# A change to a kernel

A Trainium2 kernel in Tile. Each change is traced through the code before it is run; then its result is given, and at the end why.

## The inputs

From the reference program:

~~~python
D_MODEL = 1024
BATCH = 1
SEQ = 1024
DEPTH = 2
N_MIXERS = 2
RMS_EPS = 1e-6
ROPE_THETA = 10000.0
Q_BLOCK = 128
MAX_POS_OFFSET = 4096
DA_HEADS = 8
DA_QK_DIM = 64
DA_V_DIM = 2 * DA_QK_DIM
DA_WIDTH = DA_HEADS * DA_V_DIM
MLA_HEADS = 8
MLA_Q_LORA = 384
MLA_KV_LORA = 256
MLA_NOPE = 128
MLA_ROPE = 64
MLA_V = 128
MLA_WIDTH = MLA_HEADS * MLA_V
MLA_IN = MLA_Q_LORA + MLA_KV_LORA + MLA_ROPE + MLA_WIDTH
kernel_name = "hybrid_diffattn_mla_adaln_encoder"
_drawn_inputs = setup_inputs
def setup_inputs(seed: int = 0) -> dict:
    key = jax.random.key(seed)
    ks = jax.random.split(key, 24)
    f32 = jnp.float32
    nrm = lambda k, shape, fan_in: jax.random.normal(k, shape, f32) * (fan_in ** -0.5)
    gain = lambda k, n: 1.0 + 0.02 * jax.random.normal(k, (n,), f32)
    D = D_MODEL
    x = jax.random.normal(ks[0], (BATCH, SEQ, D), f32)
    c = jax.random.normal(ks[1], (BATCH, D), f32)
    offs = jax.random.randint(ks[2], (BATCH, 1), 0, MAX_POS_OFFSET, dtype=jnp.int32)
    positions = offs + jnp.arange(SEQ, dtype=jnp.int32)[None, :]
    return {
        "x": x,
        "c": c,
        "positions": positions,
        "ada_w0": nrm(ks[3], (D, 3 * D), D),
        "ada_b0": 0.02 * jax.random.normal(ks[4], (3 * D,), f32),
        "norm_g0": gain(ks[5], D),
        "w_in0": nrm(ks[6], (D, 4 * DA_WIDTH), D),
        "lam_q1": 0.1 * jax.random.normal(ks[7], (DA_QK_DIM,), f32),
        "lam_k1": 0.1 * jax.random.normal(ks[8], (DA_QK_DIM,), f32),
        "lam_q2": 0.1 * jax.random.normal(ks[9], (DA_QK_DIM,), f32),
        "lam_k2": 0.1 * jax.random.normal(ks[10], (DA_QK_DIM,), f32),
        "subln_g": gain(ks[11], DA_V_DIM),
        "w_out0": nrm(ks[12], (DA_WIDTH, D), DA_WIDTH),
        "ada_w1": nrm(ks[13], (D, 3 * D), D),
        "ada_b1": 0.02 * jax.random.normal(ks[14], (3 * D,), f32),
        "norm_g1": gain(ks[15], D),
        "w_in1": nrm(ks[16], (D, MLA_IN), D),
        "q_a_norm_g": gain(ks[17], MLA_Q_LORA),
        "w_q_b": nrm(ks[18], (MLA_Q_LORA, MLA_HEADS * (MLA_NOPE + MLA_ROPE)), MLA_Q_LORA),
        "kv_a_norm_g": gain(ks[19], MLA_KV_LORA),
        "w_kv_b": nrm(ks[20], (MLA_KV_LORA, MLA_HEADS * (MLA_NOPE + MLA_V)), MLA_KV_LORA),
        "w_out1": nrm(ks[21], (MLA_WIDTH, D), MLA_WIDTH),
        "final_norm_g": gain(ks[22], D),
    }
def setup_inputs(seed=0):
    import zlib
    import numpy as np
    out = dict(_drawn_inputs(seed))
    spreads = {}
    factors = {'ada_b0': 2.765,
     'norm_g0': 6.017,
     'lam_q1': 200.0,
     'lam_k1': 64.0,
     'lam_q2': 8.0,
     'lam_k2': 8.0,
     'subln_g': 6.983,
     'ada_b1': 4.924,
     'norm_g1': 8.0,
     'q_a_norm_g': 8.0,
     'kv_a_norm_g': 8.0,
     'final_norm_g': 19.962}
    for name, (base, spread) in spreads.items():
        noise = np.random.default_rng([zlib.crc32(name.encode()), seed]).standard_normal(out[name].shape)
        drawn = base * np.exp(spread * noise) if base else spread * noise
        out[name] = __import__('jax').numpy.asarray(drawn.astype(out[name].dtype))
    for name, factor in factors.items():
        out[name] = (out[name] * factor).astype(out[name].dtype)
    return out
~~~

## The kernel

This version passes the check below. Parts that the changes do not touch are left out, as marked.

~~~python
import math
from contextlib import ExitStack, nullcontext
import numpy as np
import concourse.bass as bass
import concourse.tile as tile
from concourse import mybir
from concourse._compat import with_exitstack
from concourse.masks import make_identity
F32 = mybir.dt.float32
F32R = mybir.dt.float32r
I32 = mybir.dt.int32
BF16 = mybir.dt.bfloat16
# ... lines 13 to 16 left out
DRAM = bass.MemoryType.DRAM
P = 128
D = 1024
T = 1024
NT = T // P
KT = D // P
HF = 512
NH = 8
# ... lines 25 to 27 left out
_W = [("norm_g0", KT), ("ada_bsh0", KT), ("ada_bsc0", KT), ("norm_g1", KT), ("ada_bsh1", KT),
      ("ada_bsc1", KT), ("subln_g", 1), ("q_a_norm_g", 3), ("kv_a_norm_g", 2), ("inv", 1), ("ada_bg0", KT), ("ada_bg1", KT)]
VEC, NVEC = {}, 0
for _n, _c in _W:
    VEC[_n] = (NVEC, _c)
# ... lines 33 to 39 stand in the diff
V_LATE = 6
MODS = (2, 2, 2, 2, 0, 0, 0, 0)
MODS_K = 4
V1_AT = (3, 3)
NORM_AT = 5
PRE0 = (0, 0, 0, 0, 1, 2, 2, 3, 2, 2, 2)
# ... lines 46 to 53 stand in the diff
WV1 = 3
ADA_B = 4
X1_AT = 6
# ... lines 57 to 69 left out
SC0 = 64 ** -0.5
SC1 = 192 ** -0.5
def f32v(ap):
    return ap.bitcast(F32)
@with_exitstack
def trunk(ctx: ExitStack, tc: tile.TileContext, A, out):
    nc = tc.nc
    SP, PE, V, S, G = nc.sync, nc.tensor, nc.vector, nc.scalar, nc.gpsimd
    def pool(stack, name, bufs=1, side="left", space=None):
        kw = dict(name=name, bufs=bufs, reuse_waits="tile")
        if space is not None:
            kw["space"] = space
            if space == DRAM:
                kw.pop("reuse_waits")
        else:
            kw["side"] = side
        return stack.enter_context(tc.tile_pool(**kw))
# ... lines 87 to 107 left out
                return psa.tile([P, HF], F32, name=name, tag="acc", bufs=2)
            tag = "accx"
        return ps.tile(shape or [P, HF], F32, name=name, tag=tag, bufs=NB[tag])
    dr = pool(ctx, "dr", bufs=1, space=DRAM)
    padr = pool(ctx, "padr", side="right")
    padr.tile([P, PADR], F32, name="padr")
    wst = pool(ctx, "wst", side="right")
    vS = [[dr.tile([4, 2, P, 2, 4, P], F32, name=f"vS{l}_{f}") for f in range(2)] for l in range(2)]
    oF = [dr.tile([NH, 2, P, HF], F32, name=f"oF{l}") for l in range(2)]
    tS = [dr.tile([7, 4, P, HF], F32, name=f"tS{l}") for l in range(2)]
# ... lines 118 to 124 stand in the diff
    ones = const.tile([P, P], F32, name="ones")
    V.memset(ones, 1.0)
    cosT = const.tile([P, T], F32, name="cosT")
    sinT = const.tile([P, T], F32, name="sinT")
    vec = const.tile([P, NVEC], F32, name="vec")
    SP.dma_start(vec, A["vec"])
    def part(name):
        lo, n = VEC[name]
        return vec[:, lo : lo + n]
# ... lines 134 to 146 left out
        G.tensor_tensor(out=y, in0=w, in1=mhalf[:, :n], op=ALU.pow)
        return y
    def mm3(psum, ah, al, bh, bl, first, last, skip=False):
        PE.matmul(psum, ah, bh, start=first, stop=False, skip_group_check=skip)
        PE.matmul(psum, ah, bl, start=False, stop=False, skip_group_check=skip)
        mm3.last = PE.matmul(psum, al, bh, start=False, stop=last, skip_group_check=skip).ins
    mk = {}
    def behind(eng):
        return tc.issue_after(mk[eng]) if eng in mk else nullcontext()
    def in_turn(ins):
        return tc.keep_in_program_order(ins) if mk else ins
    def load_strip(srcs, nks, wp=None, pair_of=None):
        return split_strip(fetch_strip(srcs, nks), wp, pair_of)
    def fetch_strip(srcs, nks):
        raws = []
        for src, nk in zip(srcs, nks):
            raw = wst.tile([P, HF], F32, name="wraw", tag="wraw", bufs=2)
            fetch_strip.last = SP.dma_start(raw[:, : nk * P], src).ins
            raws.append((raw, nk))
        return raws
    def split_strip(raws, wp=None, pair_of=None):
        hi, lo = [], []
        for raw, nk in raws:
            h_, l_ = split_raw(raw, nk, wp, pair_of)
            hi += h_
            lo += l_
        return hi, lo
    def split_raw(raw, nk, wp=None, pair_of=None):
        hi, lo = [], []
# ... lines 176 to 189 left out
        load_strip.last = cp.ins
# ... lines 191 to 193 left out
        for raw, nk in raws:
# ... lines 195 to 202 left out
        acc = bank("acc", "acc")
# ... lines 204 to 209 left out
        hi, lo = w
        acc = bank("acc", "acc")
# ... lines 212 to 216 left out
    def gen_half(w, rhs, half, consume):
        hi, lo = w
        n = len(hi)
        for k in range(n):
            if k == 0:
                acc = bank("acc", "acc")
            rh, rl = rhs[k][half]
            mm3(acc, hi[k], lo[k], rh, rl, k == 0, k == n - 1)
            if k == n - 1:
                consume(acc)
            yield
    def gen_strips(items, ready):
        n = len(ready)
        raws = items[n][0]()
        for i, (_, rhs, consume) in enumerate(items):
            w = ready[i] if i < n else nxt
            nxt = ([], [])
            at = [0, 5][: len(raws)] if i >= n - 1 else []
            for half in range(2):
                for k, _ in enumerate(gen_half(w, rhs, half, lambda acc, half=half, consume=consume: consume(acc, half))):
                    if half == 1 and k in at:
                        for a, b in zip(nxt, split_raw(*raws.pop(0))):
                            a += b
                        if not raws and i + 2 < len(items):
                            raws = items[i + 2][0]()
                            at = at[: at.index(k) + 1]
                    yield
    class Side:
        def __init__(self):
            self.q = []
        def add(self, *entries):
            self.q += entries
        def tick(self):
            if self.q:
                t = self.q.pop(0)
                if t:
                    t()
        def flush(self):
            while self.q:
                self.tick()
    side = Side()
    class Stream:
        def __init__(self, gen):
            self.gen = gen
            self.count = 0
        def step(self, n):
            for _ in range(n):
                if next(self.gen, self) is self:
# ... lines 265 to 284 stand in the diff
        def rot():
            in_turn(G.tensor_mul(sw, sw, sinT[:, cs]))
            if add is G:
                in_turn(G.tensor_add(r, r, sw))
        def fin():
            if add is not G:
                with behind("V"):
# ... lines 292 to 303 stand in the diff
            S.copy(qa[64:128, 1, :], r[64:128])
        in_turn(G.tensor_sub(qb[0:64, 0, :], r[0:64], f32v(qa[0:64, 0, :])))
        in_turn(G.tensor_sub(qb[64:128, 1, :], r[64:128], f32v(qa[64:128, 1, :])))
# ... lines 307 to 314 stand in the diff
        SP.dma_start(
            vS[l][fh][:, th, :, :, tl, :].rearrange("h p l d -> p l h d"),
            f32v(v).rearrange("p l (h d) -> p l h d", h=4),
        )
    def load_v(vp, l, h):
        vt = []
        for th in range(2):
            t = vp.tile([P, 2, 4, P], F32R, name="vt", tag="vt", bufs=3)
            SP.dma_start(f32v(t), vS[l][h // 4][h % 4, th])
            vt.append(t)
# ... lines 325 to 332 left out
        mk["V"] = V.tensor_sub(ptl[kh][:, :, dst], tr, f32v(pth[kh][:, :, dst])).ins
# ... lines 334 to 340 left out
    def softmax_part(ap_, s_ps, zs, bufs=3):
# ... lines 342 to 346 left out
    def bcast_rows(sp, y, tag, bufs):
        d_ = dr.tile([HF], F32, name="bc_d", tag="bcd", bufs=4)
# ... lines 349 to 352 left out
    def t3(ap_):
        return ap_.rearrange("p (t q) -> p t q", t=4)
    def mod_load(src, mp, nb, tag="ada"):
        w = mp.tile([P, D], F32, name="ada", tag=tag, bufs=nb)
        mod_load.last = SP.dma_start(w, src).ins
        return w
    def mod_dot(w, bias, acc, c_):
        return V.tensor_tensor_reduce(out=w, in0=w, in1=c_, scale=0.5, scalar=bias, op0=ALU.mult, op1=ALU.add, accum_out=acc)
# ... lines 361 to 365 left out
        return V.scalar_tensor_tensor(out=a_[:, js], in0=a_[:, js], scalar=1.0, in1=g[:, js], op0=ALU.add, op1=ALU.mult).ins
    def mod_job(n):
        j, i = divmod(n, 2)
        _, bsh, bsc, a_, b_ = mods[1]
        bias, acc = ((bsh, b_), (bsc, a_))[i]
# ... lines 371 to 381 left out
        for j, x_ in enumerate(xs):
# ... lines 383 to 388 left out
        _, _, _, a_, b_ = mods[l]
# ... lines 390 to 397 left out
        hh, hl = dst
# ... lines 399 to 408 left out
    h0 = [[(Hp.tile([P, HF], F32R, name=f"h0h{k}_{f}"), Hp.tile([P, HF], F32R, name=f"h0l{k}_{f}")) for f in range(2)] for k in range(KT)]
    stW = ExitStack()
    wp = pool(stW, "wp0", side="right")
    st1b = ExitStack()
    p1b = pool(st1b, "p1b", side="right")
    st1 = ExitStack()
    stG = ExitStack()
    pg = pool(stG, "pg")
    p1 = pool(st1, "p1a")
# ... lines 418 to 421 left out
            x_ = [p1.tile([P, D], F32, name="xt", tag="xt", bufs=6)]
# ... lines 423 to 432 left out
        return V.tensor_tensor_reduce(out=junk[:, :n], in0=piece, in1=piece, scale=1.0, scalar=0.0, op0=ALU.mult, op1=ALU.add, accum_out=dst)
# ... lines 434 to 439 left out
        raw = p1b.tile([P, HF], F32, name="wvr", tag="wvr", bufs=2)
        SP.dma_start(raw, src)
        return raw
    def load_wv(src, eng=G):
        return split_wv(fetch_wv(src), eng)
    def split_wv(raw, eng=G):
        h_ = p1b.tile([P, HF], F32R, name="wvh", tag="wv", bufs=16)
        l_ = p1b.tile([P, HF], F32R, name="wvl", tag="wv", bufs=16)
        S.copy(h_, raw)
        split_wv.last = eng.tensor_sub(l_, raw, f32v(h_)).ins
# ... lines 450 to 453 left out
        for _ in range(n):
# ... lines 455 to 482 left out
        V.scalar_tensor_tensor(out=ang, in0=kk, scalar=-C3, in1=ang, op0=ALU.mult, op1=ALU.add)
# ... lines 484 to 498 left out
        with tc.issue_after(c_act if j in X_ACT0 else c_last):
# ... lines 500 to 530 left out
    vacc = [bank("acc", "vacc") for _ in range(4)]
    kacc = bank("acc", "kacc")
    wv0, wk0 = [], [[], []]
    def ada_pair():
        t = pg.tile([P, 2, HF], F32R, name="wq0", tag="ada", bufs=2)
        return t[:, 0, :], t[:, 1, :]
    mod_home = [lambda src: mod_load(src, p1, ADA_B)]
    mods_g = gen_mods(lambda src: mod_home[0](src), c2)
    m_last = None
    for k in range(-1, KT + SKEW):
# ... lines 541 to 587 left out
        hh, hl = h0[k0][0]
        for tt in range(4):
            c_ = slice(tt * P, (tt + 1) * P)
            PE.matmul(vacc[tt], hh[:, c_], wh, start=k0 == 0, stop=False)
            PE.matmul(vacc[tt], hh[:, c_], wl, start=False, stop=False)
        PE.matmul(kacc, wk0[0][k0], hh, start=k0 == 0, stop=False)
        PE.matmul(kacc, wk0[1][k0], hh, start=False, stop=False)
        for tt in range(4):
            PE.matmul(vacc[tt], hl[:, tt * P : (tt + 1) * P], wh, start=False, stop=k0 == KT - 1)
        PE.matmul(kacc, wk0[0][k0], hl, start=False, stop=k0 == KT - 1)
# ... lines 598 to 613 left out
    qacc = strip_half(wq0, h0, 0)
    q_mm = mm3.last
    for tt in range(4):
        store_v(0, p1b, vacc[tt], tt, 0)
    vacc = [bank("acc", "vacc") for _ in range(4)]
    for k in range(KT + SKEW1):
        if k < KT:
            if 0 < k <= MODS_K:
                next(mods_g)
            with tc.issue_after(q_split), tc.issue_after(q_mm):
                h_last = h_chunk(0, xs1, k, h0[k][1], p1, V if k in HL_V else G, k % 2 == 1)
        if k >= SKEW1:
            k0 = k - SKEW1
            hh, hl = h0[k0][1]
            for tt in range(4):
# ... lines 629 to 635 stand in the diff
        c_ = slice(tl * P, (tl + 1) * P)
# ... lines 637 to 694 stand in the diff
        S.activation(th, c_, AF.Tanh, scale=0.5)
        V.scalar_tensor_tensor(out=c_, in0=th, scalar=1.0, in1=c_, op0=ALU.add, op1=ALU.mult)
        SP.dma_start(zS[h, half], c_)
# ... lines 698 to 766 stand in the diff
        zq.append(next(zw, None))
        acc = bank("acc", "zacc")
        for k in range(4):
# ... lines 770 to 843 stand in the diff
        V.tensor_mul(lam4[:, 2 * i, :], lam4[:, 2 * i, :], lam4[:, 2 * i + 1, :])
        V.reduce_sum(lp[:, i : i + 1], lam4[:, 2 * i, :], axis=AX.X)
# ... lines 846 to 858 stand in the diff
        es = []
        qa, qb = QS[h][half]
        for c in range(2):
            s_ps = bank("sc", "s", [P, T])
            for src, fst in ((qa, True), (qb, False)):
                for kc in range(2):
                    PE.matmul(s_ps[:, kc * HF : (kc + 1) * HF], src[:, c, ql], KS[h][kc][:, c, :], start=fst, stop=not fst)
            with tc.issue_after(combined[-1]) if c == 0 and combined else nullcontext():
                es.append(softmax_part(None if c else ep, s_ps, zs[c], 1 if ep is a0a else 3))
# ... lines 868 to 871 left out
        V.tensor_scalar(z1, z1, z0, neglam[:, 0:1], op0=ALU.mult, op1=ALU.mult)
        combined.append(V.scalar_tensor_tensor(out=e0, in0=e1, scalar=z1[:, 0:1], in1=e0, op0=ALU.mult, op1=ALU.add).ins)
        return e0
    first, combined = [], []
    for tt in range(8):
        if tt == V_LATE:
            psum("ps2", sc=2, tr=1, pv=1)
            zz0 = sm.tile([P, 4], F32, name="zz")
# ... lines 880 to 893 stand in the diff
        a0b.tile([P, HF], F32, name=n, tag=n, bufs=nb)
    def finish(o, y, l, h, half, dst, ap_, dgs):
        if dst is None:
            b, rb = bcast_rows(ap_, y, "osq", 4)
            def scale():
                in_turn(G.tensor_mul(t3(o), t3(o), rb))
# ... lines 900 to 906 stand in the diff
            return
        rb = bank("z", "rb") if l else Y[1]
        for j in range(4):
            js = slice(j * P, (j + 1) * P)
            S.mul(dgs[:, js], ident, y[:, j : j + 1])
# ... lines 912 to 914 left out
    def head_out(o_, o, sq):
        S.activation(sq, o_, AF.Square, scale=1.0 / GUARD)
        S.mul(o, o_, g8[:, 0:1])
    def subln(o, sq, zz, half, h, dst):
# ... lines 919 to 922 left out
        def rest():
# ... lines 924 to 927 left out
            fin = sm.tile([P, 4], F32, name="sl_f")
# ... lines 929 to 966 left out
        prev, last = tails
# ... lines 968 to 979 left out
        prev, last = tails
# ... lines 981 to 993 left out
    def attn0(h, fills, extra=None, late=None):
        def close(half, o_, zz):
            if late and half == 1:
                ctx_["late"] = late(o_, zz)
                return
            o = a0b.tile([P, HF], F32, name="o", tag="o", bufs=2)
            sq = a0b.tile([P, HF], F32, name="osq", tag="osq", bufs=4)
            head_out(o_, o, sq)
            subln(o, sq, zz, half, h, None)
# ... lines 1003 to 1033 left out
    def gate_steps0():
# ... lines 1035 to 1037 left out
        jobs = [mod_job(n) for n in range(sum(MODS) + MODS_K, 2 * KT)]
        late = len(jobs)
# ... lines 1040 to 1057 left out
            t = pg.tile([P, D], F32, name=name, tag="ada", bufs=2)
            return t[:, :HF], t[:, HF:]
        def put(*pairs):
            for n, t in pairs:
                SP.dma_start(tS[0][n, h], t)
        for h in range(4):
# ... lines 1064 to 1076 left out
            t2 = a0c.tile([P, HF], F32, name="ot2", tag="ot2", bufs=2)
# ... lines 1078 to 1101 left out
    def combine(a11, a12, a21, a22):
        in_turn(G.tensor_add(a22, a21, a22))
        in_turn(G.tensor_sub(a21, a11, a21))
        yield
        in_turn(G.tensor_sub(a11, a22, a11))
        in_turn(G.tensor_sub(a12, a12, a11))
        yield
    stT = ExitStack()
    a0c = pool(stT, "a0c")
    gate0, slot0 = gate_steps0(), 0
    def gate_step0():
# ... lines 1113 to 1128 stand in the diff
            self.raws, self.A, self.W = {}, {}, {}
            self.kept = {n: [None] * 4 for n in range(7)}
        def fetch_a(self, n, h):
            if self.kept[n][h] is None:
                self.raws[n, h, "A"] = self.load(self.home_a(n), oF[self.l][4 * (n > 0) + h, n // 6] if n in (0, 1, 6) else sS[self.l][(1, 0, 3, 2)[n - 2], h])
        def fetch_w(self, n, h):
            self.raws[n, h, "W"] = self.load(self.home_w(n, h), tS[self.l][n, h])
        def load(self, home, src):
            ins = SP.dma_start(f32v(home[1]), src)
# ... lines 1138 to 1141 left out
        def split_a(self, n, h, eng=V):
            raw = self.kept[n][h]
            hi, lo, raw = self.raws.pop((n, h, "A")) if raw is None else (*self.home_a(n), raw)
            self.put(raw, hi, lo, eng)
            self.A[n, h] = hi, lo
        def split_w(self, n, h):
            hi, lo, raw = self.raws.pop((n, h, "W"))
            self.put(raw, hi, lo, G)
            self.W[n, h] = hi, lo
        def put(self, raw, hi, lo, eng):
            with behind("S"):
                S.copy(hi, raw)
            sub = eng.tensor_sub(lo, raw, f32v(hi))
            if eng is G:
                in_turn(sub)
                self.sub = sub.ins
        def fetch(self, n):
            for h in range(4):
                self.fetch_a(n, h)
                self.fetch_w(n, h)
# ... lines 1162 to 1167 left out
        def mm(self, n, acc, h, i, c=slice(0, HF), start=False):
# ... lines 1169 to 1218 left out
    def keep_p1(accs):
        for acc in accs:
            t = wst.tile([P, HF], F32, name="p1", tag="wraw", bufs=2)
            with behind("S"):
                S.copy(t, acc)
            p1s.append(t)
    p1s = []
    pre0 = Pre7(sv0, keep_p1)
# ... lines 1227 to 1232 stand in the diff
            sv0.fetch_w(0, 0)
        if i < Z_LAST:
            return
# ... lines 1236 to 1242 left out
        def both(n, h):
            sv.split_a(n, h, G)
            sv.split_w(n, h)
# ... lines 1246 to 1251 stand in the diff
            pw = pool(stO, "pw0", side="right")
            k0["o"] = pw.tile([P, HF], F32, name="o7")
            k0["sq"] = wst.tile([P, HF], F32, name="sq7", tag="gz", bufs=3)
# ... lines 1255 to 1286 left out
        if i == 8:
            sv.split_w(1, 3)
            a11, a12, a21, a22 = k0["pair"]
            for n, t in ((2, a11), (3, a22), (4, a12), (5, a21)):
                sv.kept[n][2] = t
        for _ in range(PRE0[i]):
# ... lines 1293 to 1296 left out
        def f():
            fin = subln(o, sq, zz, 1, NH - 1, o)
            for n, t in ((2, k0["11"]), (3, sq), (4, k0["12"]), (5, k0["21"]), (6, o)):
                sv0.kept[n][3] = t
            def g():
                fin()
                V.tensor_add(sq, k0["21"], o)
                V.tensor_sub(k0["21"], k0["11"], k0["21"])
                V.tensor_sub(k0["11"], sq, k0["11"])
                V.tensor_sub(k0["12"], k0["12"], k0["11"])
            return g
# ... lines 1308 to 1332 left out
        for tt in range(4 * g, 4 * g + 4):
# ... lines 1334 to 1338 left out
    def add0(tt, acc, f, final=False):
# ... lines 1340 to 1363 left out
        for _ in range((3, 3, 2, 0)[i]):
            next(sp)
    sv0.split_a(1, 3, G)
    for _ in combine(*k0["pair"]):
# ... lines 1368 to 1393 left out
    sp = sv0.splits(2)
    with tc.issue_after(e_last):
        for _ in sp:
# ... lines 1397 to 1403 left out
    sp = sv0.splits(3)
# ... lines 1405 to 1416 left out
    for n, rows, acc, f in ((3, 4, Z, 1), (4, 0, Z, 1), (5, 4, Y, 1), (6, 4, Y, 0)):
        sp = sv0.splits(n + 1) if n < 6 else None
# ... lines 1419 to 1450 left out
                            raw = wst.tile([P, HF], F32, name="wraw", tag=tag, bufs=nb)
# ... lines 1452 to 1472 left out
    wp = pool(stw, "wp1", side="right")
# ... lines 1474 to 1476 left out
    def rpt(name, dt=F32):
        return wp.tile([P, HF], dt, name=name, tag="rp", bufs=6)
    def kp_half(half, acc):
        cs = slice(half * HF, half * HF + HF)
        raw, sw, r = [rpt("kp_" + x_) for x_ in ("raw", "sw", "r")]
# ... lines 1482 to 1491 left out
        def put():
            V.tensor_add(r, r, raw)
            hi = sw.bitcast(F32R)
            S.copy(hi, r)
            S.copy(KP[half][0:64], r[0:64])
            V.tensor_sub(KP[half][64:128], r[64:128], sw[64:128])
# ... lines 1498 to 1501 left out
        return p4.tile([P, HF], F32, name=name, tag="zraw", bufs=6)
# ... lines 1503 to 1506 left out
        for n, d_ in ((2, t2d), (1, t1d)):
# ... lines 1508 to 1532 left out
            return [pl.tile([P, HF], F32R, name="t4" + x_, tag=tag, bufs=4) for x_ in "hl"]
# ... lines 1534 to 1552 left out
        for k, _ in enumerate(gen_half(w, h1, half, consume)):
# ... lines 1554 to 1559 left out
        sums, last = [None, None], [None, None]
        def put(i, half, acc):
            t = rpt("craw") if dst and i == 0 else lr.tile([P, HF], F32, name="craw", tag="craw", bufs=7)
            S.copy(t, acc)
            craw[i][half] = t
            if i == 0:
                sums[half] = lr.tile([P, HF], F32, name="csum", tag="csum", bufs=2)
                lm["S"] = S.activation(sums[half], acc, AF.Square).ins
            else:
                s2 = rpt("csq")
                lm["S"] = S.activation(s2, acc, AF.Square).ins
                if i < n - 1:
                    lm["V"] = V.tensor_add(sums[half], sums[half], s2).ins
                else:
                    last[half] = s2
# ... lines 1575 to 1614 left out
        for _ in gen_half(w4[1], h1, 0, put):
# ... lines 1616 to 1620 left out
        for _ in range(17):
            side.add(None, None, lambda: next(cg), None, None)
        acc = bank("acc", "acc")
# ... lines 1624 to 1630 left out
    zraw = []
    def z_fetch(p, parts):
        for m, f in parts:
            raw = p4.tile([P, HF], F32, name="zraw", tag="zraw", bufs=6)
# ... lines 1635 to 1639 left out
        for half in range(2):
            def put(acc, half=half):
                SP.dma_start(zS[h, half], silu_gate(wp, acc))
# ... lines 1643 to 1651 left out
        for _ in range(1, NH // 2):
# ... lines 1653 to 1657 left out
            s1 = p4.tile([P, HF], F32, name="zs1", tag="zraw", bufs=6)
# ... lines 1659 to 1664 left out
    zw = z_weights()
    zq = [next(zw), next(zw)]
    def product(rhs):
        hi, lo = zq.pop(0)
        zq.append(next(zw, None))
        acc = bank("acc", "zacc")
# ... lines 1671 to 1673 left out
    def z_pair(p, late=lambda i: None):
        more = p + 1 < NH // 2
        u = rpt("zu")
        S.copy(u, product(h1q(0, 0)))
        acc = product(h1q(1, 0))
# ... lines 1679 to 1717 left out
    CK, CQ = [[None, None] for _ in range(2)], [[None, None] for _ in range(3)]
# ... lines 1719 to 1825 left out
        def f(acc, half):
            hi, lo = xt2k("kn_h"), xt2k("kn_l")
            S.copy(hi, acc)
            V.tensor_sub(lo, acc, f32v(hi))
            KN.setdefault(h, [None, None])[half] = (hi, lo)
        return f
    def qn_done(h):
        def f(acc, half):
            hi, lo = xt2k("qn_h"), xt2k("qn_l")
            S.mul(hi, acc, SC1)
            V.scalar_tensor_tensor(out=lo, in0=acc, scalar=SC1, in1=f32v(hi), op0=ALU.mult, op1=ALU.subtract)
            QN.setdefault(h, [None, None])[half] = (hi, lo)
        return f
    def qp_done(h):
        def f(acc, half):
            rot, fin = rope(wp, acc, half, SC1, G, G if h or half else V)
            def g():
                qa = ap.tile([P, 2, HF], F32R, name="qpa", tag="qps", bufs=4)
                qb = ap.tile([P, 2, HF], F32R, name="qpb", tag="qps", bufs=4)
                stack_q(qa, qb, fin())
                QP.setdefault(h, [None, None])[half] = qa, qb
            side.add(None, rot, *[None] * (h > 0 and not half))
            if h and half:
                late_q.append(g)
            elif half:
                first_q.append(g)
            else:
                side.add(g)
# ... lines 1854 to 1887 left out
        def close(half, o_, zz):
            if late and half == 1:
                ctx_["late"] = late(o_, zz, ctx_["gz"])
                return
            o = ap2.tile([P, HF], F32, name="o1", tag="o", bufs=2)
            V.scalar_tensor_tensor(out=o, in0=o_, scalar=0.5, in1=ctx_["gz"], op0=ALU.mult, op1=ALU.mult)
            V.reciprocal(zz, zz)
            finish(o, zz, 1, h, half, None, ap2, None)
# ... lines 1896 to 2011 left out
        def f():
            V.reciprocal(zz, zz)
            finish(o, zz, 1, NH - 1, 1, o, None, dgs)
            for n, t in ((2, a11_), (3, dgs), (4, a12_), (5, a21_), (6, o)):
                sv.kept[n][3] = t
            V.tensor_add(dgs, a21_, o)
            V.tensor_sub(a21_, a11_, a21_)
            V.tensor_sub(a11_, dgs, a11_)
            V.tensor_sub(a12_, a12_, a11_)
# ... lines 2021 to 2034 left out
    def add_to(tt, acc, f, a=0, b=HF, piece=False):
# ... lines 2036 to 2049 left out
        else:
            sums = V.scalar_tensor_tensor(out=w, in0=ss, scalar=1.0 / D, in1=w, op0=ALU.mult, op1=ALU.add).ins
# ... lines 2052 to 2064 left out
        def second():
            V.scalar_tensor_tensor(out=full[:, c2_], in0=full[:, c2_], scalar=y, in1=fg[:, c2_], op0=ALU.mult, op1=ALU.mult)
            SP.dma_start(out[tt][:, c2_], full[:, c2_])
        def first_():
            S.mul(full[:, c1], full[:, c1], y)
            SP.dma_start(out[tt][:, c1], full[:, c1])
# ... lines 2071 to 2153 left out
def layout(inputs):
    I = {k: np.asarray(v) for k, v in inputs.items()}
    ca = np.ascontiguousarray
    A = {}
# ... lines 2158 to 2204 left out
def kernel(**inputs):
# ... lines 2206 to 2208 left out
    A = layout(inputs)
# ... lines 2210 to 2218 left out
~~~

## The check

Each version is built for the chip and then run in the instruction-level simulator with its race detector on. The run must end, and the outputs must be finite and agree with the reference within bounds. A version can fail by a data race, a semaphore race, a deadlock, NaN or inf, wrong values, a read of memory that it has not written, or a refusal by the build. The simulator fills memory that was never written with NaN and refuses most reads of bytes that still belong to an earlier tile. Tile gives a tile its slot at its first write; tiles of one tag take their slots in the order in which the code first writes them, while other ready work may be reordered; a deadlock over slots is found when the kernel is built.

## Change 1, to the kernel above

~~~diff
--- before.py
+++ after.py
@@ -33,7 +33,8 @@
     NVEC += _c
 DEF = 7
 ROT = 3
-FILL0 = ((1, 1, 1, 1, 1, 0), (1, 0, 1, 0, 1, 0)) * 3 + ((1, 1, 1, 1, 1, 0), (1, 0, 1, 0, 0, 0))
+FILL0 = ((1, 1, 1, 1, 1, 0), (1, 0, 1, 0, 1, 0)) * 4
+FILL6 = ((1, 1, 1, 1, 0, 0), (1, 0, 1, 0, 1, 0)) * 2 + ((1, 1, 1, 0, 1, 0), (1, 0, 1, 0, 0, 0)) * 2
 FILL1 = ((1, 0, 1, 0), (0, 1, 0, 0)) * 4
 SPL1 = 2
 Z_PRE = 16
@@ -46,8 +47,9 @@
 PRE1 = (0, 0, 0, 0, 0, 0, 0, 1, 1, 1, 1)
 LAST1 = (((0, 1), 0, HF), ((2,), 0, HF), ((3,), 0, 256), ((3,), 256, HF))
 Z_LAST = 1
-Z_PAIRS = 3
-FILL7 = ((0, 1, 1, 1, 1, 0), (0, 1, 1, 1, 0, 0))
+FRONT = (2, 4, 6)
+ORDER0 = ((1, 1), (0, 1), (2, 1), (1, 3), (2, 2), (0, 3), (2, 3), (1, 5), (2, 4), (0, 5), (2, 5), (1, 7), (2, 6), (0, 7), (2, 7))
+FILL7 = ((0, 1, 1, 1, 0, 0), (0, 1, 1, 1, 0, 0))
 G_WAIT = 5
 G1_AT = 7
 VB = (3, 3)
@@ -118,7 +120,8 @@
     sS = [dr.tile([4, 2, P, HF], F32, name=f"sS{l}") for l in range(2)]
     x1S = dr.tile([NT, P, D], F32, name="x1S")
     zS = dr.tile([NH, 2, P, HF], F32, name="zS")
-    rS = dr.tile([2, 2, P, HF], F32, name="rS")
+    rS = [[[dr.tile([P, HF], F32, name=f"rS{k}{h}{f}") for f in range(2)] for h in range(NH)] for k in range(2)]
+    hS = [[[dr.tile([2, P, HF], F32, name=f"hS{k}{h}{f}") for f in range(2)] for h in range(NH)] for k in range(2)]
     gateS = [dr.tile([D], F32, name=f"gateS{l}") for l in range(2)]
     ident = const.tile([P, P], F32, name="ident")
     make_identity(nc, ident)
@@ -265,20 +268,17 @@
                     return
                 self.count += 1
                 side.tick()
-    def rope(rp, acc, half, scale, eng=G, add=V, parked=None):
+    def rope(rp, acc, half, scale, eng=G, add=V):
         cs = slice(half * HF, half * HF + HF)
         raw = rp.tile([P, HF], F32, name="rp_raw", tag="rp", bufs=6)
         sw = rp.tile([P, HF], F32, name="rp_sw", tag="rp", bufs=6)
         r = rp.tile([P, HF], F32, name="rp_r", tag="rp", bufs=6)
-        src = raw if parked is None else parked
-        if parked is not None:
-            SP.dma_start(raw, parked)
-        elif scale == 1.0:
+        if scale == 1.0:
             S.copy(raw, acc)
         else:
             S.mul(raw, acc, scale)
         for q in range(4):
-            SP.dma_start(sw[q * 32 : q * 32 + 32], src[(q ^ 1) * 32 : (q ^ 1) * 32 + 32])
+            SP.dma_start(sw[q * 32 : q * 32 + 32], raw[(q ^ 1) * 32 : (q ^ 1) * 32 + 32])
         r_ = eng.tensor_mul(r, raw, cosT[:, cs])
         if eng is G:
             in_turn(r_)
@@ -292,12 +292,6 @@
                     V.tensor_add(r, r, sw)
             return r
         return rot, fin
-    def stack_k(t, r):
-        with behind("S"):
-            S.copy(t[0:64, 0, :], r[0:64])
-            S.copy(t[64:128, 1, :], r[64:128])
-        in_turn(G.tensor_sub(t[64:128, 0, :], r[0:64], f32v(t[0:64, 0, :])))
-        in_turn(G.tensor_sub(t[0:64, 1, :], r[64:128], f32v(t[64:128, 1, :])))
     def stack_q(qa, qb, r):
         with behind("S"):
             S.copy(qa[0:64, 0, :], r[0:64])
@@ -307,8 +301,39 @@
         for t in (qa, qb):
             SP.dma_start(f32v(t[64:128, 0, :]), f32v(t[0:64, 0, :]))
             SP.dma_start(f32v(t[0:64, 1, :]), f32v(t[64:128, 1, :]))
+    def rot_job(kind, h, half, eng, raw=None):
+        cs = slice(half * HF, half * HF + HF)
+        b = {"raw": raw}
+        turn_ = in_turn if eng is G else lambda ins: ins
+        def rpt(name):
+            return wp.tile([P, HF], F32, name=name, tag="rp", bufs=6)
+        def fetch():
+            src = b["raw"]
+            if src is None:
+                src = rS[kind][h][half]
+                b["raw"] = rpt("rp_raw")
+                SP.dma_start(b["raw"], src)
+            b["sw"] = rpt("rp_sw")
+            for q in range(4):
+                SP.dma_start(b["sw"][q * 32 : q * 32 + 32], src[(q ^ 1) * 32 : (q ^ 1) * 32 + 32])
+        def first_():
+            b["r"] = rpt("rp_r")
+            turn_(eng.tensor_mul(b["r"], b["raw"], cosT[:, cs]))
+        def second():
+            turn_(eng.tensor_mul(b["sw"], b["sw"], sinT[:, cs]))
+            turn_(eng.tensor_add(b["r"], b["r"], b["sw"]))
+        def high():
+            with behind("S"):
+                S.copy(b["sw"].bitcast(F32R), b["r"])
+        def low():
+            turn_(eng.tensor_sub(b["raw"].bitcast(F32R), b["r"], b["sw"]))
+            for l_, t in enumerate((b["sw"], b["raw"])):
+                SP.dma_start(hS[kind][h][half][l_], t)
+        return fetch, first_, second, high, low
+    def slots(kind, h, half):
+        return hS[kind][h][half].rearrange("l (c p) d -> p (l c) d", c=2)
     def store_v(l, sp, acc, tt, fh, tag="vst", bufs=None):
-        v = sp.tile([P, 2, HF], F32R, name="v_hl", tag=tag, bufs=bufs or VB[l])
+        v = sp.tile([P, 2, HF], F32R, name="tk" if tag == "tk" else "v_hl", tag=tag, bufs=bufs or VB[l])
         store_v.act = S.copy(v[:, 0, :], acc).ins
         V.tensor_sub(v[:, 1, :], acc, f32v(v[:, 0, :]))
         th, tl = tt // 4, tt % 4
@@ -629,7 +654,7 @@
                 c_ = slice(tt * P, (tt + 1) * P)
                 mm3(vacc[tt], hh[:, c_], hl[:, c_], wv0[k0][0], wv0[k0][1], k0 == 0, k0 == KT - 1)
     for tt in range(4):
-        store_v(0, p1, vacc[tt], 4 + tt, 0, "xt", 6)
+        store_v(0, p1b, vacc[tt], 4 + tt, 0)
     def v0_tile(tt, fh, wv):
         half, tl = tt // 4, tt % 4
         acc = bank("acc", "vps")
@@ -637,58 +662,79 @@
         for k in range(KT):
             hh, hl = h0[k][half]
             mm3(acc, hh[:, c_], hl[:, c_], wv[k][0], wv[k][1], k == 0, k == KT - 1)
-        if tt < V_LATE:
-            store_v(0, p1b, acc, tt, fh)
-        else:
-            store_v(0, pm, acc, tt, fh, "ada", 3)
+            side.tick()
+        store_v(0, tp, acc, tt, fh, "tk", 16)
     KS, QS, GZ = {}, {}, {}
-    def k_done(h):
-        def f(acc, half, parked=None):
-            rot, fin = rope(wp, acc, half, 1.0, *[G if h else V] * 2, parked)
-            def g():
-                t = a0a.tile([P, 2, HF], F32R, name="ks", tag="ks", bufs=4)
-                stack_k(t, r.pop() if r else fin())
-                KS.setdefault(h, [None, None])[half] = t
-            r = []
-            sum_ = [lambda: r.append(fin()), None] if h else []
-            side.add(*[None] * ROT, rot, *[None] * (DEF - 1 - ROT), *sum_, g)
-        return f
-    def q_done(h):
-        def f(acc, half, parked=None):
-            rot, fin = rope(wp, acc, half, SC0, *[G if h else V] * 2, parked)
-            def g():
-                qa = a0a.tile([P, 2, HF], F32R, name="qa", tag="qs", bufs=4)
-                qb = a0a.tile([P, 2, HF], F32R, name="qb", tag="qs", bufs=4)
-                stack_q(qa, qb, r.pop() if r else fin())
-                QS.setdefault(h, [None, None])[half] = qa, qb
-            r = []
-            sum_ = [lambda: r.append(fin()), None] if 0 < h < 5 else []
-            side.add(*[None] * ROT, rot, *[None] * (DEF - 1 - ROT - (h == NH - 1)), *sum_, g)
-        return f
     def silu_gate(tp, acc):
         th = tp.tile([P, HF], F32, name="zth", tag="rp", bufs=6)
         gz = wst.tile([P, HF], F32, name="gz", tag="gz", bufs=3)
         S.activation(th, acc, AF.Tanh, scale=0.5)
         silu_gate.last = V.scalar_tensor_tensor(out=gz, in0=th, scalar=1.0, in1=acc, op0=ALU.add, op1=ALU.mult).ins
         return gz
+    def rot_done(kind, h):
+        def f(acc, half):
+            raw = wp.tile([P, HF], F32, name="rp_raw", tag="rp", bufs=6)
+            if kind:
+                S.copy(raw, acc)
+            else:
+                S.mul(raw, acc, SC0)
+            fetch, *steps = rot_job(kind, h, half, G, raw)
+            fetch()
+            side.add(*[None] * ROT, *steps[:2], None, *steps[2:])
+        return f
+    def load_k(h):
+        KS[h] = [a0a.tile([P, 2, HF], F32R, name="ks", tag="ks", bufs=4) for _ in range(2)]
+        for half, t in enumerate(KS[h]):
+            v = slots(1, h, half)
+            SP.dma_start(f32v(t[0:64]), v[:, 0::3])
+            for c in range(2):
+                SP.dma_start(f32v(t[64:128, c, :]), v[:, 2 - c])
+    def load_q(h, half):
+        q_ = [a0a.tile([P, 2, HF], F32R, name="q" + x_, tag="qs", bufs=4) for x_ in "ab"]
+        v = slots(0, h, half)
+        for l_, t in enumerate(q_):
+            for g in range(2):
+                SP.dma_start(f32v(t[64 * g : 64 * g + 64]), v[:, 2 * l_ : 2 * l_ + 2])
+        QS.setdefault(h, [None, None])[half] = q_
     def z_done(h):
         def f(acc, half):
-            GZ.setdefault(h, [None, None])[half] = silu_gate(wp, acc)
+            t = wp.tile([P, HF], F32, name="zth", tag="rp", bufs=6)
+            S.activation(t, acc, AF.Tanh, scale=0.5)
+            V.scalar_tensor_tensor(out=t, in0=t, scalar=1.0, in1=acc, op0=ALU.add, op1=ALU.mult)
+            SP.dma_start(zS[h, half], t)
         return f
-    def strip0(kind, h):
-        return lambda: fetch_strip([A["w_s0"][kind, h, f] for f in range(2)], [4, 4])
-    items = []
-    for h in range(NH):
-        items += [(strip0(1, h), h0, k_done(h)), (strip0(0, h), h0, q_done(h))]
-    items.append((strip0(2, NH - 1), h0, z_done(NH - 1)))
-    def park(kind, scale):
+    def load_gate(h, half):
+        t = wst.tile([P, HF], F32, name="gz", tag="gz", bufs=3)
+        SP.dma_start(t, zS[h, half])
+        GZ.setdefault(h, [None, None])[half] = t
+    def raw_of(kind, h, f):
+        raw = wst.tile([P, HF], F32, name="wraw", tag="wraw", bufs=2)
+        SP.dma_start(raw, A["w_s0"][kind, h, f])
+        return raw
+    def gen_strips0(ready, raws):
+        w = ready
+        for i, (kind, h) in enumerate(ORDER0):
+            consume = (z_done if kind == 2 else lambda h: rot_done(kind, h))(h)
+            nxt = ([], [])
+            u = 0
+            for half in range(2):
+                for _ in gen_half(w, h0, half, lambda acc: consume(acc, half)):
+                    if i + 1 < len(ORDER0) and u in (5, 13):
+                        for a, b in zip(nxt, split_raw(raws.pop(0), 4)):
+                            a += b
+                    if i + 2 < len(ORDER0) and u in (8, 15):
+                        raws.append(raw_of(*ORDER0[i + 2], u > 8))
+                    u += 1
+                    yield
+            w = nxt
+    def park(kind, h, scale):
         def f(acc, half):
             t = wp.tile([P, HF], F32, name="rp_park", tag="rp", bufs=6)
             if scale == 1.0:
                 S.copy(t, acc)
             else:
                 S.mul(t, acc, scale)
-            SP.dma_start(rS[kind, half], t)
+            SP.dma_start(rS[kind][h][half], t)
         return f
     def gate_out(h, half, c_):
         th = wst.tile([P, HF], F32, name="zth", tag="gz", bufs=3)
@@ -698,69 +744,83 @@
     def h0q(q, half):
         return [h0[4 * q + k][half] for k in range(4)]
     with tc.issue_after(mod_load.last):
-        z6raw = fetch_strip([A["w_s0"][2, NH - 2, f] for f in range(2)], [4, 4])
+        z0raw = [raw_of(2, 0, f) for f in range(2)]
     with tc.issue_after(h_last):
-        park(1, 1.0)(kacc, 0)
-    park(0, SC0)(qacc, 0)
+        park(1, 0, 1.0)(kacc, 0)
+    park(0, 0, SC0)(qacc, 0)
     st1.close()
     st1b.close()
     stZ, stT0 = ExitStack(), ExitStack()
     zp = pool(stZ, "zp")
     tp = pool(stT0, "tp", side="right")
-    TK = {n: [None] * 4 for n in range(1, 5)}
+    def tk():
+        t = tp.tile([P, 2, HF], F32R, name="tk", tag="tk", bufs=16)
+        return t[:, 0, :], t[:, 1, :]
+    TK = {n: [tk() for _ in range(4)] for n in (2, 1, 3, 4)}
     zraw = []
+    def zrt(name):
+        return zp.tile([P, HF], F32, name=name, tag="zraw", bufs=6)
     def z0_fetch(p, parts):
         for m, f in parts:
-            raw = zp.tile([P, HF], F32, name="zraw", tag="zraw", bufs=8)
-            SP.dma_start(raw, A["w_s0"][2, 2 * p + m, f])
+            raw = zrt("zraw")
+            SP.dma_start(raw, A["w_s0"][1 - m, FRONT[p], f])
             zraw.append(raw)
+    def rpt0(name):
+        return wp.tile([P, HF], F32, name=name, tag="rp", bufs=6)
     def zt(name):
-        return zp.tile([P, HF], F32, name=name, tag="zt", bufs=8)
+        return zp.tile([P, HF], F32, name=name, tag="zt", bufs=12)
     def combos0():
         todo_ = []
         def split_t():
             n, k, t = todo_.pop(0)
-            hi, lo = TK[n][k] = [tp.tile([P, HF], F32R, name=f"t{n}{k}{x_}") for x_ in "hl"]
+            hi, lo = TK[n][k]
             S.copy(hi, t)
             V.tensor_sub(lo, t, f32v(hi))
         def later(*job):
             if todo_:
                 split_t()
             todo_.append(job)
+        c_, d_, t2 = [None] * 4, [None] * 4, [None] * 4
+        parts = [[[f32v(x_) for x_ in h0[k + 4 * q][half]] for half in range(2) for q in range(2)] for k in range(4)]
         for k in range(4):
-            (ah, al), (bh, bl), (ch, cl), (dh, dl) = [[f32v(x_) for x_ in h0[k + 4 * q][half]] for half in range(2) for q in range(2)]
-            c_, d_, t1, t2, t3, t4 = [zt(x_) for x_ in ("tc", "td", "t1f", "t2f", "t3f", "t4f")]
-            V.tensor_add(c_, ch, cl)
-            V.tensor_sub(t1, c_, ah)
+            (ah, al), _, (ch, cl), (dh, dl) = parts[k]
+            c_[k], t1, d_[k], t2[k] = zt("tc"), rpt0("t1f"), zt("td"), zt("t2f")
+            V.tensor_add(c_[k], ch, cl)
+            V.tensor_sub(t1, c_[k], ah)
             V.tensor_sub(t1, t1, al)
             later(1, k, t1)
             yield
-            V.tensor_add(d_, dh, dl)
-            V.tensor_sub(t2, d_, t1)
-            later(2, k, t2)
+            V.tensor_add(d_[k], dh, dl)
+            V.tensor_sub(t2[k], d_[k], t1)
+            later(2, k, t2[k])
             yield
-            V.tensor_sub(t4, bh, t2)
-            V.tensor_add(t4, t4, bl)
-            later(4, k, t4)
+            if k == 1:
+                zq.append(next(zw))
+                yield
+        for k in range(4):
+            V.tensor_sub(c_[k], d_[k], c_[k])
+            later(3, k, c_[k])
             yield
-            V.tensor_sub(t3, d_, c_)
-            later(3, k, t3)
+        for k in range(4):
+            bh, bl = parts[k][1]
+            V.tensor_sub(t2[k], bh, t2[k])
+            V.tensor_add(t2[k], t2[k], bl)
+            later(4, k, t2[k])
             yield
         split_t()
         yield
     def z0_weights():
-        for _ in range(Z_PAIRS):
-            a11, a12 = zraw[:2]
-            yield split_raw(a11, 4)
-            yield split_raw(a12, 4)
-            a21, a22 = zraw[2:4]
+        for _ in FRONT:
+            a11, a12, a21, a22 = zraw[:4]
             del zraw[:4]
-            s1 = zp.tile([P, HF], F32, name="zs1", tag="zraw", bufs=8)
+            w = split_raw(a11, 4)
+            s1, s4 = zrt("zs1"), zrt("zs4")
             V.tensor_add(s1, a21, a22)
             V.tensor_sub(a21, a11, a21)
             V.tensor_sub(a11, s1, a11)
-            V.tensor_sub(a12, a12, a11)
-            for t in (a12, a11, s1, a21, a22):
+            V.tensor_sub(s4, a12, a11)
+            yield w
+            for t in (a12, s4, a11, s1, a21, a22):
                 yield split_raw(t, 4)
     def product0(rhs):
         hi, lo = zq.pop(0)
@@ -770,74 +830,105 @@
             mm3(acc, hi[k], lo[k], *rhs[k], k == 0, k == 3)
             side.tick()
         return acc
-    def rpt0(name):
-        return wp.tile([P, HF], F32, name=name, tag="rp", bufs=6)
-    def z0_pair(p):
-        more = p + 1 < Z_PAIRS
-        u = rpt0("zu")
+    def z0_pair(p, late):
+        h, more = FRONT[p], p + 1 < len(FRONT)
+        def out(kind, half, t):
+            if not kind:
+                S.mul(t, t, SC0)
+            SP.dma_start(rS[kind][h][half], t)
+        u = zt("zu")
         S.copy(u, product0(h0q(0, 0)))
-        c_ = rpt0("z11")
+        c_ = zt("z11")
         V.tensor_add(c_, product0(h0q(1, 0)), u)
-        gate_out(2 * p, 0, c_)
-        v = rpt0("zv")
+        out(1, 0, c_)
+        v = zt("zv")
         S.copy(v, product0(h0q(1, 1)))
         if not p:
             side.flush()
-        if more:
-            z0_fetch(p + 1, ((0, 0), (0, 1)))
+            add_jobs([(kind, 0, half) for kind in (1, 0) for half in range(2)] + [(kind, FRONT[0], half) for kind in (1, 0) for half in range(2)], V)
         V.tensor_add(u, product0(TK[2]), u)
-        u5 = rpt0("zu5")
+        late(0)
+        u5 = zt("zu5")
         V.tensor_add(u5, product0(TK[1]), u)
         V.tensor_add(v, v, u5)
-        gate_out(2 * p, 1, v)
-        if more:
-            z0_fetch(p + 1, ((1, 0), (1, 1)))
+        out(1, 1, v)
+        late(1)
         acc = product0(TK[3])
-        V.tensor_add(u5, acc, u5)
+        c_ = zt("z22")
+        V.tensor_add(c_, acc, u5)
         V.tensor_add(u, acc, u)
-        gate_out(2 * p + 1, 1, u5)
+        out(0, 1, c_)
+        late(2)
         V.tensor_add(u, product0(TK[4]), u)
-        gate_out(2 * p + 1, 0, u)
+        out(0, 0, u)
+        late(3)
+    def add_jobs(jobs, eng):
+        jobs = [rot_job(*j, eng) for j in jobs]
+        side.add(jobs[0][0], None, None)
+        for a, b in zip(jobs, jobs[1:] + [[None]]):
+            side.add(b[0], None, *a[1:])
+    wv1 = []
+    wvraw = []
+    def fetch_v1(n):
+        for _ in range(n):
+            raw = zrt("wvr")
+            SP.dma_start(raw, A["w_v0"][len(wv1) + len(wvraw), 1])
+            wvraw.append(raw)
+    def split_v1(n):
+        for _ in range(n):
+            raw = wvraw.pop(0)
+            h_, l_ = tk()
+            S.copy(h_, raw)
+            G.tensor_sub(l_, raw, f32v(h_))
+            wv1.append((h_, l_))
     z0_fetch(0, ((0, 0), (0, 1), (1, 0), (1, 1)))
+    zw = z0_weights()
+    zq = []
     cg = combos0()
-    for _ in range(17):
+    for _ in range(18):
         side.add(lambda: next(cg), None)
-    for _ in gen_half(wk0, h0, 1, lambda acc: park(1, 1.0)(acc, 1)):
+    for _ in gen_half(wk0, h0, 1, lambda acc: park(1, 0, 1.0)(acc, 1)):
         side.tick()
-    wz6 = split_strip(z6raw)
-    for _ in gen_half(wq0, h0, 1, lambda acc: park(0, SC0)(acc, 1)):
+    wz0 = split_strip([(t, 4) for t in z0raw])
+    for _ in gen_half(wq0, h0, 1, lambda acc: park(0, 0, SC0)(acc, 1)):
         side.tick()
-    zw = z0_weights()
-    zq = [next(zw)]
     for half in range(2):
-        def put(acc, half=half):
-            SP.dma_start(zS[NH - 2, half], silu_gate(wp, acc))
-        for _ in gen_half(wz6, h0, half, put):
+        for _ in gen_half(wz0, h0, half, lambda acc: z_done(0)(acc, half)):
             side.tick()
     zq.append(next(zw))
-    k1raw = None
-    for p in range(Z_PAIRS):
-        if p == Z_PAIRS - 1:
-            k1raw = fetch_strip([A["w_s0"][1, 1, f] for f in range(2)], [4, 4])
-        z0_pair(p)
-    assert not side.q and next(zw, None) is None
-    stT0.close()
+    def late(p, i):
+        if p + 1 < len(FRONT):
+            if i < 2:
+                z0_fetch(p + 1, ((i, 0), (i, 1)))
+            return
+        if i == 0:
+            z1raw = [raw_of(*ORDER0[0], f) for f in range(2)]
+            pre.append(z1raw)
+        if i < 2:
+            fetch_v1(2)
+        if i == 2:
+            split_v1(2)
+        if i == 3:
+            fetch_v1(2)
+            split_v1(2)
+            fetch_v1(2)
+            split_v1(4)
+    pre = []
+    for p in range(len(FRONT)):
+        z0_pair(p, lambda i: late(p, i))
+    side.flush()
+    assert next(zw, None) is None
     stZ.close()
-    st1b = ExitStack()
-    p1b = pool(st1b, "p1c", side="right")
     st2a = ExitStack()
     a0a = pool(st2a, "a0a")
-    stm = ExitStack()
-    pm = pool(stm, "pm")
-    mod_home[0] = lambda src: mod_load(src, pm, 3)
-    wk1 = split_strip(k1raw)
+    mod_home[0] = lambda src: mod_load(src, pg, 2)
+    w1 = split_strip([(t, 4) for t in pre[0]])
+    load_k(0)
     for half in range(2):
-        k_done(0)(None, half, rS[1, half])
-    wv1 = [load_wv(A["w_v0"][k, 1], V) for k in range(KT)]
-    for half in range(2):
-        q_done(0)(None, half, rS[0, half])
-    stream0 = Stream(gen_strips(items[2:], [wk1]))
-    lam4 = p1b.tile([P, 4, 64], F32, name="lam4", tag="lam", bufs=1)
+        load_q(0, half)
+    stream0 = Stream(gen_strips0(w1, [raw_of(*ORDER0[1], f) for f in range(2)]))
+    add_jobs([(kind, FRONT[1], half) for kind in (1, 0) for half in range(2)], G)
+    lam4 = wp.tile([P, HF], F32, name="lam4", tag="rp", bufs=6)[:, :256].rearrange("p (a b) -> p a b", a=4)
     SP.dma_start(lam4, A["lam"].to_broadcast([P, 4, 64]))
     lp = sm.tile([P, 2], F32, name="lp")
     for i in range(2):
@@ -846,13 +937,9 @@
     S.activation(lp, lp, AF.Exp)
     V.tensor_sub(neglam, lp[:, 1:2], lp[:, 0:1])
     V.tensor_scalar(neglam, neglam, -LAM0, None, op0=ALU.add)
-    pend = [t for t in side.q if t]
-    side.q.clear()
-    with tc.issue_after(split_wv.last):
-        for t in pend[:4]:
-            t()
     turn = 0
     stream0.step(Z_PRE)
+    add_jobs([(kind, FRONT[2], half) for kind in (1, 0) for half in range(2)], G)
     def q_tile(h, half, ti, zz, ep, mid=lambda i: None):
         ql = slice(ti * P, (ti + 1) * P)
         zs = [zz[:, ti : ti + 1], sm.tile([P, 1], F32, name="z1")]
@@ -880,14 +967,10 @@
             first += [zz0, q_tile(0, 0, 0, zz0, a0a, lambda c: None if c else v0_tile(V_LATE, 1, wv1))]
         for _ in range(MODS[tt]):
             next(mods_g)
-        for t in pend[2 + 2 * tt : 4 + 2 * tt] if tt else ():
-            with tc.issue_after(split_wv.last):
-                t()
         if tt != V_LATE:
             v0_tile(tt, 1, wv1)
     assert next(mods_g, 0) == 0
-    stm.close()
-    st1b.close()
+    stT0.close()
     st2b = ExitStack()
     a0b = pool(st2b, "a0b")
     for n, nb in (("osq", 4), ("o", 2)):
@@ -900,7 +983,7 @@
                 hooks.append(lambda: hooks.append(store))
             def store():
                 SP.dma_start(oF[l][h, half], o)
-            if l == 0 and (h, half) >= (NH - 2, 1):
+            if l == 0:
                 hooks.append(lambda: hooks.append(scale))
             else:
                 hooks.append(scale)
@@ -1113,16 +1196,20 @@
         nonlocal slot0
         next(gate0, None)
         slot0 += 1
-    def load_gates(h):
-        GZ[h] = [wst.tile([P, HF], F32, name="gz", tag="gz", bufs=3) for _ in range(2)]
-        for half in range(2):
-            SP.dma_start(GZ[h][half], zS[h, half])
     def beside0(h, i):
-        if i == 1:
-            load_gates(h)
+        if i in (1, 5):
+            load_gate(h, i > 1)
+        bring(h, i)
         gate_step0()
+    def bring(h, i):
+        if h and i == 0:
+            load_q(h, 1)
+        if h < NH - 1 and i == 4:
+            load_k(h + 1)
+        if h < NH - 1 and i == 7:
+            load_q(h + 1, 0)
     for h in range(NH - 1):
-        attn0(h, lambda i: FILL0[i], lambda i, h=h: beside0(h, i))
+        attn0(h, lambda i, h=h: (FILL6 if h == NH - 2 else FILL0)[i], lambda i, h=h: beside0(h, i))
     class Seven:
         def __init__(self, l, home_a, home_w):
             self.l, self.home_a, self.home_w = l, home_a, home_w
@@ -1227,6 +1314,7 @@
     pw = None
     def extra0(i):
         nonlocal xp, pw
+        bring(NH - 1, i)
         if i < 4:
             gate_step0()
         if i == 1:
@@ -1246,6 +1334,8 @@
         if i == Z_LAST:
             stream0.step(99)
             side.flush()
+            for half in range(2):
+                load_gate(NH - 1, half)
             stW.close()
             stH.close()
             xp = pool(stX, "xp", side="right")
~~~

### Trace

1. Hunks in the diff's order.
 - Fill tables: `FILL0`, new `FILL6`, `FILL7`, and `FRONT`, `ORDER0` in place of `Z_PAIRS`.
 - DRAM: `rS` becomes one tile per kind, head and half, and `hS` is new with [2, P, HF].
 - `rope` loses `parked`, `stack_k` goes, and `rot_job`, `slots` and the `tk` tag of `store_v` come in.
 - `v0_tile` ticks `side` and stores through `tp`. `k_done`/`q_done` become `rot_done` plus `load_k`/`load_q`, with `load_gate`, `raw_of`, `gen_strips0`.
 - Front phase: TK tiles under tag `tk` (16), `zraw` 6, `zt` 12, pairs now of k and q of heads 2, 4, 6, plus `add_jobs`, `fetch_v1`, `split_v1`, `late`.
 - After it: no `pm` and no `p1c`, `lam4` moves to tag `rp`, and `add_jobs` is called twice around `stream0.step(Z_PRE)`.
 - Attention: `bring`, `beside0`, the hook delay for every head, and late gate loads.

2. Does the stream still end in time? `ORDER0` has 15 strips of 16 units, 240 in all. `Z_PRE` gives 16. Six heads at 4*(5+3)=32, less the 5 of head 0's first tile, which is taken from `first`, give 187. `FILL6` gives 2*(4+3)+2*(4+2)=26. `FILL7` gives 3+3=6. The total is 235, as it was for the old tables (16+212+7). `stream0.step(99)` closes the remainder before `load_gate(NH - 1, half)`.

3. Do the high/low slots land where `stack_k` and `stack_q` put them? `slots` makes j = 2l + c. `v[:, 0::3]` takes j=0 and j=3, so rows 0:64 get high c0 and low c1. `v[:, 2 - c]` gives low c0 and high c1 to rows 64:128. That equals the removed `stack_k`. `load_q` puts high c0, c1 in both halves of `qa` and low in `qb`, which equals `stack_q` after its DMAs. Values agree.

4. Weight order in the pairs. `z0_weights` yields a11, a12, s4, a11', s1, a21, a22. The products consume (0,0), (1,0), (1,1), TK2, TK1, TK3, TK4, the order of the earlier code. `combos0` yields 8+1+4+4+1=18, and 18 are queued. Its 36 entries meet 32 ticks before the first product and 4 inside it, so TK is ready. `zraw` holds a11, a12, a21, a22, s1, s4, which is 6. At `late(0)` six weights have been generated, a11 and a12 among them, so the two new fetches have slots.

5. The `tk` ring: 16 TK tiles, then 8 from `split_v1`, then 8 from `v0_tile`. The first eight written are TK1 and TK2, both used up before `late(2)` of the last pair. The eight stores take the slots of TK3 and TK4, finished by TK4's product. `fetch_v1` indices run 0..7 and eight splits follow. This ring closes.

6. Tag `rp`, 6 slots, in the first `add_jobs` (heads 0 and 2, V). Entries: F0, N, N, then per job: next fetch, N, first, second, high, low. A fetch takes raw and sw, and `first_` takes r. The peak is raw0, sw0, raw1, sw1, r0: 5 slots. After `low` of job 0 two remain, F2 brings four, r1 five. Nothing else in the pairs takes `rp` (they use `zt`). The reads of `rS[..][2]` also come after their writes: for example (0,2,0) is fetched at tick 33 and written by tick 16. This use is sound.

7. Tag `rp` in the second use: `add_jobs([(kind, FRONT[1], half) ...], G)` is queued just before `stream0.step(Z_PRE)`, and the stream's first strip is (1,1), whose consumer is `rot_done`. That consumer takes slots at once: `raw = wp.tile(... tag="rp", bufs=6)`, then `fetch()` allocates `b["sw"]`. Only its later steps go to the end of the `side` queue. Can six slots carry both? `side` is empty at the start because of `side.flush()`, and `lam4` is read out by the two `reduce_sum` lines.

8. By hand, with one tick per unit after the generator's work:
 - tick 1: F0 takes raw0, sw0.
 - tick 4: F1 takes raw1, sw1.
 - ticks 6, 7: `first_` takes r0, then `second`. Live 5.
 - unit 8: `gen_half` reaches k == 7 (n = 8 from two raws of 4), consume runs. rawA takes slot 6. swA is a seventh and must wait.
 - ticks 8, 9: `high`, `low` of job 0. These take no new tile, so r0, sw0 and raw0 do free, and swA gets its slot. Live: raw1, sw1, rawA, swA.
 - tick 10: F2 takes raw2, sw2. Live: 6.
 - tick 12: `first_` of job 1 asks for r1. No slot is free.

9. Can any of those six be released without r1? raw1 and sw1 are last read in `low` of job 1 (the tensor_sub and the `hS` DMAs), which needs r1. raw2 and sw2 need r2, first written after r1. rawA and swA are last used in the `low` of strip k1, which needs rA. That sits behind the whole 27-entry `add_jobs` list in the FIFO, so rA is also first written after r1. All six holders therefore wait for r1 itself or for tiles of the same tag whose first writes follow r1.

10. Could reordering rescue it? First writes within one tag keep code order: rawA, swA, raw2, sw2, r1, ..., rA. So rA cannot overtake r1 and F2 cannot be delayed behind r1. Step 8's wait at swA was curable because job 0 needed no more slots; the wait at r1 is not. Unit 16 would add rawB and swB, making it worse. The old code avoided this shape: `rope` wrote all three tiles at once and no fetch stood ahead in the queue.

11. Remaining places, briefly. `split_v1` runs a subtraction on G with SBUF operands only, which the Trainium skill's PSUM page allows (GpSimd is barred from PSUM only). The `ks` and `qs` rings of 4 hold two heads' K and two halves' Q. Whether `tp` and `a0a` fit together cannot be totalled, since pool lines are left out.

12. Weighing: data mapping, weight order and the `tk`, `zraw` and `zt` rings hold. The `rp` ring is exhausted on every schedule at the first strip of `stream0`, a cycle over slots that the build should report before any run. The remaining doubt is a space refusal, not visible in the printed lines. The forecast is a deadlock.

Verdict before the run: it deadlocks (chance of passing: 6 in 100).

### Result

The version deadlocked.

~~~text
DeadlockException: Deadlock detected!
Tile rp_r_1911 (needed by I-1912, InstTensorTensor from kernel.py::321) is waiting for a slot of tag 'rp' of pool 'wp0' (bufs=6); all of that tag's slots are held by rp_raw_1851, rp_raw_1878, rp_raw_1898, rp_sw_1853, rp_sw_1880, rp_sw_1900.
Tile wraw_2461 (needed by I-2462, InstDMACopy from kernel.py::712) is waiting for a slot of tag 'wraw' (without tag= or offset=, a tile's tag is its name) of pool 'wst' (bufs=2); all of that tag's slots are held by wraw_1890, wraw_1942.
Tile acc_2457 (needed by I-2458, InstMatmult from kernel.py::153) is waiting for a slot of tag 'acc' (without tag= or offset=, a tile's tag is its name) of pool 'psacc' (bufs=2); all of that tag's slots are held by acc_1886, acc_2345.
Tile ada_3098 (needed by I-3099, InstDMACopy from kernel.py::382) is waiting for a slot of tag 'ada' (without tag= or offset=, a tile's tag is its name) of pool 'pg' (bufs=2); all of that tag's slots are held by ada_2864, ada_2935.
Tile vt_3805 (needed by I-3806, InstDMACopy from kernel.py::348) is waiting for a slot of tag 'vt' (without tag= or offset=, a tile's tag is its name) of pool 'a0b' (bufs=3); all of that tag's slots are held by vt_3150, vt_3152, vt_3803.
If the tiles on a line above must be live at the same time, raise bufs= for their tag or give some of them another tag.
  line 2305, in kernel: with tile.TileContext(nc) as tc:
~~~

## Trying a fix

Steps 7 to 10 found it: `rp_r_1911` is r1, and its six holders are raw and sw of job 1 (1851, 1853), of strip (1, 1) (1878, 1880) and of job 2 (1898, 1900). The `FRONT[1]` jobs must queue behind the first strip's rotation entries.

~~~diff
--- before.py
+++ after.py
@@ -928,5 +928,4 @@
         load_q(0, half)
     stream0 = Stream(gen_strips0(w1, [raw_of(*ORDER0[1], f) for f in range(2)]))
-    add_jobs([(kind, FRONT[1], half) for kind in (1, 0) for half in range(2)], G)
     lam4 = wp.tile([P, HF], F32, name="lam4", tag="rp", bufs=6)[:, :256].rearrange("p (a b) -> p a b", a=4)
     SP.dma_start(lam4, A["lam"].to_broadcast([P, 4, 64]))
@@ -940,5 +939,5 @@
     turn = 0
     stream0.step(Z_PRE)
-    add_jobs([(kind, FRONT[2], half) for kind in (1, 0) for half in range(2)], G)
+    add_jobs([(kind, h, half) for h in FRONT[1:] for kind in (1, 0) for half in range(2)], G)
     def q_tile(h, half, ti, zz, ep, mid=lambda i: None):
         ql = slice(ti * P, (ti + 1) * P)
~~~

After `Z_PRE` seven entries of strip (1, 1) remain. The eight jobs add 3 + 48 = 51, so 58 entries meet the 64 ticks of the eight `v0_tile` calls. The first fetch follows the strip's `low`, and the jobs peak at five `rp` slots. Later k and q strips add eight entries per eight units. The other waiting tags look like consequences; the `ada` ring, cut to two, rests partly on left-out lines, as do timing races and hidden stream steps. Chance of passing: 72 in 100.

The patched version passed the check.

The run confirms that the `rp` cycle is gone and that nothing it hid fails the check, the `ada` ring cut to two included, which the try took partly from left-out lines; it was not run on a chip. This is a cure by order. It gives up the overlap of the `FRONT[1]` jobs with the first 16 units of `stream0`. All eight jobs and the rings of the change stay.

## Why change 1 failed

The rule is the one stated under the check: tiles of one tag are first written in the order in which the code writes them. When every slot of a tag is held until a step that itself needs a later tile of that tag, none of them is freed. Before the change, `rope` wrote raw, sw and r in one call, and the `rot` and `fin` that it returned needed no further `rp` tile.

On a chip. The build stops while the instructions are being ordered, so no program exists and nothing reaches a chip.

On a chip. The build stops while the instructions are being ordered, so no program exists and nothing reaches a chip.

The trace in hindsight. The forecast was right, by the right cause. Steps 8 and 9 decided it. One number is false. Step 6 says "(0,2,0) is fetched at tick 33": the entries are 3 and then 6 per job, so the seventh job's fetch is tick 4 + 6*5 = 34, still after the write at tick 16. The 240 units, the 27 entries and the 18 yields recount correctly. Step 11 left the space of `tp` and `a0a` open because pool lines were left out; the patched version keeps those tiles, and its pass settles it for the build.

To carry over. When a queue of staged jobs shares a slot tag with a producer that takes tiles at once but queues the step that frees them, count the tag's live tiles tick by tick through each call of the producer, up to the last tile that the jobs still in progress need.
